# A change to a kernel

A Trainium2 kernel in raw Bass. Each change is traced through the code before it is run; then its result is given, and at the end why.

## The inputs

From the reference program:

~~~python
D_MODEL = 1024
BATCH = 1
SEQ = 1024
DEPTH = 1
DEC_BATCH = 8
DEC_SEQ = 16
PAST_LEN = 1024
CHUNK = 64
D_RNN = 1024
N_LRU_BLOCKS = 16
LRU_BLOCK = D_RNN // N_LRU_BLOCKS
CONV_W = 4
LRU_C = 8.0
SB_HEADS = 4
SB_HEAD_DIM = 128
SB_WIDTH = SB_HEADS * SB_HEAD_DIM
Q_BLOCK = 128
KEY_BLOCK = 128
ML_HEADS = 4
ML_QK_DIM = 64
ML_V_DIM = 128
ML_QK_WIDTH = ML_HEADS * ML_QK_DIM
ML_V_WIDTH = ML_HEADS * ML_V_DIM
N_BRANCH = 3
N_EXPERTS = 32
TOP_K = 4
D_FF = 512
SWIGLU_LIMIT = 7.0
SWIGLU_ALPHA = 1.702
MAX_GROUP_BLOCK = 1024
D_PLE = 256
DN_ALPHA = (2 * DEPTH) ** 0.25
DN_BETA = (8 * DEPTH) ** -0.25
LN_EPS = 1e-5
IN_WIDTHS = (D_RNN, D_RNN, SB_WIDTH, SB_WIDTH, SB_WIDTH, ML_QK_WIDTH, ML_QK_WIDTH,
             ML_V_WIDTH, ML_V_WIDTH, ML_HEADS, ML_HEADS, N_BRANCH * D_MODEL)
N_IN = sum(IN_WIDTHS)
F_GATE_OFF = sum(IN_WIDTHS[:10])
F32 = jnp.float32
kernel_name = 'hybrid_streaming_encoder_step'
~~~

The reference program's inputs, by name, type and shape:

~~~text
x_prompt: float32 [1, 1024, 1024]
x_sample: float32 [8, 16, 1024]
cache_sb_k: float32 [1, 8, 1024, 4, 128]
cache_sb_v: float32 [1, 8, 1024, 4, 128]
state_conv: float32 [1, 8, 3, 1024]
state_lru: float32 [1, 8, 1024]
state_mlstm_c: float32 [1, 8, 4, 64, 128]
state_mlstm_n: float32 [1, 8, 4, 64]
state_mlstm_m: float32 [1, 8, 4]
p_prompt: float32 [1, 1, 1024, 256]
p_sample: float32 [1, 8, 16, 256]
w_in: float32 [1, 1024, 8200]
b_in: float32 [1, 8200]
conv_w: float32 [1, 4, 1024]
conv_b: float32 [1, 1024]
lru_wr: float32 [1, 16, 64, 64]
lru_br: float32 [1, 1024]
lru_wi: float32 [1, 16, 64, 64]
lru_bi: float32 [1, 1024]
lru_lambda: float32 [1, 1024]
ml_norm_g: float32 [1, 512]
w_pa: float32 [1, 1024, 1024]
w_pb: float32 [1, 512, 1024]
w_pc: float32 [1, 512, 1024]
w_out: float32 [1, 1024, 1024]
ln1_g: float32 [1, 1024]
ln1_b: float32 [1, 1024]
router_w: float32 [1, 1024, 32]
router_b: float32 [1, 32]
exp_w1: float32 [1, 32, 1024, 1024]
exp_b1: float32 [1, 32, 1024]
exp_w2: float32 [1, 32, 512, 1024]
exp_b2: float32 [1, 32, 1024]
ple_w: float32 [1, 256, 1024]
ple_gate_w: float32 [1, 1024, 1024]
ple_gate_b: float32 [1, 1024]
ln2_g: float32 [1, 1024]
ln2_b: float32 [1, 1024]
~~~

## The kernel

This version passes the check below. Parts that the changes do not touch are left out, as marked.

~~~python
from contextlib import ExitStack, contextmanager
import numpy as np
import concourse.bass as bass
from concourse import mybir
F32 = mybir.dt.float32
I32 = mybir.dt.int32
U32 = mybir.dt.uint32
F32R = mybir.dt.float32r
ALU = mybir.AluOpType
ACT = mybir.ActivationFunctionType
AX_X = mybir.AxisListType.X
P = 128
D = 1024
DT = D // P
# ... lines 15 to 17 left out
T = TP + TS
NT = T // P
# ... lines 20 to 28 left out
NE, TOPK, FF = 32, 4, 512
FT = FF // P
PLE = 256
# ... lines 32 to 39 left out
SLOTS = 192
NSLOT = T * TOPK + NE * SLOTS
MAXBLK = NSLOT // SLOTS
PIECES = DT + PLE // P
# ... lines 44 to 46 left out
def stage_semaphores(nc):
    owned = []
    def sem(name):
        owned.append(nc.alloc_semaphore(name))
        return owned[-1]
    yield sem
    nc.clear_and_free_semaphores(owned)
    nc.all_engine_barrier()
def bank_pairs(nc, ctx):
    return [ctx.enter_context(nc.psum_tensor(f"banks{2 * i}_{2 * i + 1}", [P, 2, 512], F32)) for i in range(4)]
class WeightStream:
    RAW, WR = 6, 10
    OFFS = (O_MO, O_MQ, O_MV, O_SK, O_SV, O_SQ)
    def __init__(self, nc, ctx, g):
        self.nc = nc
        self.source = g.w_in[0].rearrange("(k p) n -> p k n", p=P)
        raw = ctx.enter_context(nc.sbuf_tensor("w_stream", [P, self.RAW * 512], F32, side="right"))
        hi = ctx.enter_context(nc.sbuf_tensor("w_stream_high", [P, self.WR * 512], F32R, side="right"))
        lo = ctx.enter_context(nc.sbuf_tensor("w_stream_low", [P, self.WR * 512], F32R, side="right"))
        self.raw, self.hi, self.lo = (t[:].rearrange("p (s n) -> p s n", n=512) for t in (raw, hi, lo))
        self.a_raw, self.a_hi, self.a_lo = (t[:, 0:3 * DT * P].rearrange("p (s k c) -> p s k c", s=3, k=DT)
                                            for t in (raw, hi, lo))
        sem = ctx.enter_context(stage_semaphores(nc))
        self.a_in = [sem(f"a_w_in{i}") for i in range(3)]
        self.a_high = sem("a_w_high")
        self.a_split = sem("a_w_split")
        self.a_done = sem("a_proj_done")
        self.v_in = [sem(f"v_w_in{i}") for i in range(self.RAW)]
        self.v_high = sem("v_w_high")
        self.v_split = sem("v_w_split")
        self.v_free = sem("v_w_free")
        self.m_prod = sem("m_prod")
        self.b_prod = sem("b_prod")
# ... lines 80 to 118 left out
def stage_front(nc, g, x_hi, x_lo, stream):
    with ExitStack() as ctx:
        sem = ctx.enter_context(stage_semaphores(nc))
        x = ctx.enter_context(nc.sbuf_tensor("x_tokens", [P, NT, D], F32))
        rows = ctx.enter_context(nc.sbuf_tensor("vector_rows", [P, P], F32))
# ... lines 124 to 131 left out
        turned = sem("x_turned")
# ... lines 133 to 135 left out
        units = [(i, q) for i in range(NT) for q in range(2)]
# ... lines 137 to 241 left out
def stage_lru(nc, g, x_hi, x_lo, stream):
    order = [("x", 0)] + [piece for m in range(DT) for piece in (("x", m + 1), ("g", m)) if piece[1] < DT]
    at = {piece: n for n, piece in enumerate(order)}
    with ExitStack() as ctx:
        sem = ctx.enter_context(stage_semaphores(nc))
        def sb(name, shape, dt=F32):
            return ctx.enter_context(nc.sbuf_tensor(name, shape, dt))
# ... lines 249 to 392 left out
        def _(act):
# ... lines 394 to 406 left out
            def gate_tanh(m):
                for c, (lo, hi) in enumerate(CHUNKS3):
# ... lines 409 to 413 left out
                    for half in range(2):
                        rows, src = slice(64 * half, 64 * half + 64), slice(64 - 64 * half, 128 - 64 * half)
# ... lines 416 to 555 left out
def stage_ml_project(nc, g, x_hi, x_lo, turn, m, stream):
    NBK, R = 6, 3
# ... lines 558 to 560 left out
    with ExitStack() as ctx:
        sem = ctx.enter_context(stage_semaphores(nc))
        def sb(name, shape, dt=F32):
            return ctx.enter_context(nc.sbuf_tensor(name, shape, dt))
# ... lines 565 to 603 left out
        turned = sem("g_turned")
# ... lines 605 to 907 left out
        sem = ctx.enter_context(stage_semaphores(nc))
        def sb(name, shape, dt=F32):
            return ctx.enter_context(nc.sbuf_tensor(name, shape, dt))
# ... lines 911 to 1033 left out
class CacheRing:
    KR, VR = 4, 4
    def __init__(self, nc, ctx, g):
        self.close = ctx.close
        self.units = [(p, half, par) for p in range(NB // 2) for half in (1, 0) for par in range(2)]
        self.kv = [t[0].rearrange("b (j p) h d -> b p j (h d)", p=P) for t in (g.cache_k, g.cache_v)]
        self.kc = ctx.enter_context(nc.sbuf_tensor("cached_k", [P, self.KR, KB // 2, 512], F32, side="right"))
        self.vc = ctx.enter_context(nc.sbuf_tensor("cached_v", [P, self.VR, KB // 2, 512], F32, side="right"))
        sem = ctx.enter_context(stage_semaphores(nc))
        self.k_in = [sem(f"s_k_in{i}") for i in range(self.KR)]
        self.v_in = [sem(f"s_v_in{i}") for i in range(self.VR)]
# ... lines 1045 to 1057 left out
    units = [(h, qb) for h in range(H) for qb in (4, 3, 5, 2, 6, 1, 7, 0)]
    N, LAG, R, WR = len(units), 3, 4, 4
# ... lines 1060 to 1062 left out
        sem = ctx.enter_context(stage_semaphores(nc))
        def sb(name, shape):
            return ctx.enter_context(nc.sbuf_tensor(name, shape, F32))
# ... lines 1066 to 1176 left out
def stage_sb_sample(nc, g, qT, k_new, v_new, cache):
    G, HALF = NB // 2, KB // 2
    phases = [(p, half) for p in range(G) for half in (1, 0)]
    units = cache.units
    F, U, KR, VR = len(phases), len(units), cache.KR, cache.VR
    HW = HALF * P
    with ExitStack() as ctx:
        sem = ctx.enter_context(stage_semaphores(nc))
        def sb(name, shape):
            return ctx.enter_context(nc.sbuf_tensor(name, shape, F32))
# ... lines 1187 to 1464 left out
def stage_mlstm(nc, g, m, ycT, load_ahead):
    U, S_IN, E_M, G_W = range(4)
    A = HD + 1
    with ExitStack() as ctx:
        sem = ctx.enter_context(stage_semaphores(nc))
        def sb(name, shape):
            return ctx.enter_context(nc.sbuf_tensor(name, shape, F32))
# ... lines 1472 to 1827 left out
class MixInputs:
    def __init__(self, nc, ctx, sem, g):
        def sb(name, shape):
            return ctx.enter_context(nc.sbuf_tensor(name, shape, F32))
        self.g = g
        self.xa = sb("xT_then_yaT_chunk", [P, DT, CHUNK3])
        self.wg, self.wp = sb("w_gates", [P, 2, DT, P]), sb("w_proj", [P, 2, DT, P])
        self.x_in = [sem("x_x_in0"), sem("x_x_in1")]
        self.wg_in = [sem(f"x_wg_in{i}") for i in range(2)]
        self.wp_in = [sem(f"x_wp_in{i}") for i in range(2)]
        self.src = ((g.w_pa, DT, 0), (g.w_pb, H, 0), (g.w_pc, H, H))
# ... lines 1839 to 1858 left out
class OutInputs:
    WR = 3
    def __init__(self, nc, ctx, sem, g):
        self.w = ctx.enter_context(nc.sbuf_tensor("w_out_piece", [P, self.WR, 512], F32, side="right"))
        self.w_in = [sem(f"o_w_in{i}") for i in range(self.WR)]
        self.source = g.w_out[0].rearrange("(k p) n -> p k n", p=P)
# ... lines 1865 to 1868 left out
def stage_mix(nc, g, mixT, yb, yc, early, out_early):
    ORDER = [(r, m) for r in (1, 2, 0) for m in range(DT)]
    C, U = len(CHUNKS3), len(ORDER)
    units = [(c, r, m) for c in range(C) for r, m in ORDER]
    NSET, RING = 4, 3
    with ExitStack() as ctx:
        sem = ctx.enter_context(stage_semaphores(nc))
        def sb(name, shape, dt=F32):
            return ctx.enter_context(nc.sbuf_tensor(name, shape, dt))
# ... lines 1878 to 1888 left out
        x_high = sem("x_x_high")
        x_split = sem("x_x_split")
# ... lines 1891 to 1902 left out
        SRC = early.src
        Y_PARTS = {0: (0, yb, 0), 1: (H, yc, 0), DT: (0, xa, 0), 2 * DT: (H, xa, H)}
# ... lines 1905 to 1924 left out
        def _(pe):
            for n, (c, r, m) in enumerate(units):
# ... lines 1927 to 1938 left out
                _, kn, first = SRC[r]
# ... lines 1940 to 1949 left out
        def _(act):
# ... lines 1951 to 1957 left out
            def y_high_part(n):
                c = n // U
                to, src, first = Y_PARTS[n % U]
# ... lines 1961 to 1993 left out
        def _(dve):
# ... lines 1995 to 1999 left out
            def y_low_part(n):
                c = n // U
                to, src, first = Y_PARTS[n % U]
# ... lines 2003 to 2020 left out
            for n, (c, r, m) in enumerate(units):
# ... lines 2022 to 2030 left out
                first = n % U < DT
# ... lines 2032 to 2042 left out
def stage_out(nc, g, mixT, x1T, early, load_ahead):
    R, WR = 3, OutInputs.WR
    w, w_in = early.w, early.w_in
    pieces = [(half, k) for half in range(2) for k in range(DT)]
    with ExitStack() as ctx:
        sem = ctx.enter_context(stage_semaphores(nc))
        def sb(name, shape, dt=F32):
            return ctx.enter_context(nc.sbuf_tensor(name, shape, dt))
# ... lines 2051 to 2060 left out
        w_split = sem("o_w_split")
# ... lines 2062 to 2077 left out
        turned = sem("o_turned")
# ... lines 2079 to 2083 left out
        def _(sp):
# ... lines 2085 to 2088 left out
            for i in range(NT):
# ... lines 2090 to 2092 left out
                src = xp[i] if i < NT - 1 else g.x_sample.rearrange("b t d -> (b t) d")
                sp.dma_start(x[:, i % R, :], src).then_inc(x_in[i % R], 16)
                if i == 0:
                    for a, v in enumerate((g.ln1_g, g.ln1_b)):
                        sp.dma_start(norm[:, a, :], v.broadcast_to([P, D])).then_inc(norm_in, 16)
# ... lines 2098 to 2100 left out
        def _(pe):
            def turn(i):
# ... lines 2103 to 2106 left out
                for half in range(2):
# ... lines 2108 to 2113 left out
                    last.then_inc(turned, 1)
            for i in range(NT + 2):
                if i < NT:
                    pe.wait_ge(m_split, i + 1)
                    for half in range(2):
# ... lines 2119 to 2122 left out
                        for k in range(DT):
                            if i == 0:
                                pe.wait_ge(w_split, half * DT + k + 1)
# ... lines 2126 to 2133 left out
        def _(dve):
            def mix_low_part(i):
                dve.wait_ge(m_high, i + 1)
                nc.vector.tensor_tensor(m_lo[:, i % 2], mixT[:, :, i * P:(i + 1) * P], m_hi[:, i % 2].bitcast(F32),
                                        ALU.subtract).then_inc(m_split, 1)
            def w_low_part(n):
# ... lines 2140 to 2142 left out
                nc.vector.tensor_tensor(w_lo[:, k, cols], w[:, n % WR, :], w_hi[:, k, cols].bitcast(F32),
                                        ALU.subtract).then_inc(w_split, 1)
# ... lines 2145 to 2176 left out
        def _(act):
            def move(i):
                for half in range(2):
                    n = 2 * i + half
                    act.wait_ge(turned, n + 1)
                    nc.scalar.copy(x1T[:, 4 * half:4 * half + 4, i * P:(i + 1) * P],
                                   g.bank[4 + n % 4][:].rearrange("p (k t) -> p k t", k=4)).then_inc(moved, 1)
            def mix_high_part(i):
                if i >= 2:
                    act.wait_ge(prod, 2 * i - 2)
                nc.scalar.copy(m_hi[:, i % 2], mixT[:, :, i * P:(i + 1) * P]).then_inc(m_high, 1)
            mix_high_part(0)
            for n, (half, k) in enumerate(pieces):
                act.wait_ge(w_in[n % WR], 16 * (n // WR + 1))
                nc.scalar.copy(w_hi[:, k, half * 512:(half + 1) * 512], w[:, n % WR, :]).then_inc(w_high, 1)
            mix_high_part(1)
            for i in range(NT + 1):
# ... lines 2194 to 2203 left out
                if i >= 1:
                    act.dma_start(g.x1_d[(i - 1) * P:i * P, :], x[:, (i - 1) % R, :]).then_inc(x1_out[(i - 1) % R], 16)
# ... lines 2206 to 2209 left out
            act.dma_start(g.x1_d[T:T + 1, :], zero[:]).then_inc(zero_out, 16)
# ... lines 2211 to 2214 left out
        def _(pool):
            pool.memset(zero[:], 0.0).then_inc(zero_ready, 1)
            pool.wait_ge(norm_in, 32)
            for i in range(NT - 1):
                pool.wait_ge(hat_ready, i + 1)
# ... lines 2220 to 2225 stand in the diff
            return ctx.enter_context(nc.sbuf_tensor(name, shape, F32))
        self.g = g
        self.rw, self.rb = sb("router_w_sb", [P, DT, NE]), sb("router_bias", [P, NE])
        self.wr, self.p_tok = sb("ple_w_piece", [P, PIECES, 512]), sb("p_tokens", [P, 3, PLE])
        self.rw_in = sem("t_rw_in")
        self.w_in = [sem(f"t_w_in{i}") for i in range(PIECES)]
        self.p_in = [sem(f"t_p_in{i}") for i in range(3)]
    def load_piece(self, sp, n):
        half, k = n // PIECES, n % PIECES
# ... lines 2235 to 2238 left out
        rows = self.g.p_prompt[0, 0, i * P:(i + 1) * P, :] if i < NT - 1 else self.g.p_sample[0].rearrange(
            "b t d -> (b t) d")
# ... lines 2241 to 2248 left out
def stage_route(nc, g, x1T, early):
    R = 3
    rw, rb, wr, p_tok, rw_in, w_in, p_in = (early.rw, early.rb, early.wr, early.p_tok, early.rw_in, early.w_in,
                                            early.p_in)
    with ExitStack() as ctx:
        sem = ctx.enter_context(stage_semaphores(nc))
        def sb(name, shape, dt=F32):
            return ctx.enter_context(nc.sbuf_tensor(name, shape, dt))
# ... lines 2257 to 2272 left out
        before = sb("picked_before_tile", [P, NT + 1, NE])
# ... lines 2274 to 2288 left out
        x1 = sb("x1_rows", [P, R, 512])
# ... lines 2290 to 2296 left out
        table_f = spare[:, 2 * SLOTS:4 * SLOTS].rearrange("b (a s) -> b a s", a=2)
        SLOT_ROWS = ((0, P), (P, SLOTS - P))
# ... lines 2299 to 2303 left out
        table_cast = sem("t_table_cast")
        table_turned = sem("t_table_turned")
# ... lines 2306 to 2308 left out
        w_split = sem("t_w_split")
        w_free = sem("t_w_free")
        x_high = sem("t_x_high")
        x_split = sem("t_x_split")
# ... lines 2313 to 2342 left out
        prod = sem("t_prod")
        biased = sem("t_biased")
# ... lines 2345 to 2353 stand in the diff
                i, half = units[n]
                if n >= R:
                    sp.wait_ge(res_out[n % R], 16 * (n // R))
                sp.dma_start(x1[:, n % R, :], g.x1_d[i * P:(i + 1) * P, half * 512:(half + 1) * 512]
                             ).then_inc(x1_in[n % R], 16)
            for a in range(3):
                sp.dma_start(b2_raw[a * NE:(a + 1) * NE, :], g.exp_b2[0]).then_inc(b2_in, 16)
            sp.dma_start(bg[:], g.ple_gate_b.broadcast_to([P, D])).then_inc(bg_in, 16)
# ... lines 2362 to 2364 left out
            for n in range(R):
                load_rows(n)
# ... lines 2367 to 2369 left out
            for n in range(PIECES, 2 * PIECES):
                sp.wait_ge(w_split, n - PIECES + 1)
                early.load_piece(sp, n)
# ... lines 2373 to 2383 stand in the diff
            pool.wait_ge(b2_clear, 1)
            pool.memset(b2_p[:].bitcast(F32), 0.0).then_inc(b2_clear, 1)
# ... lines 2386 to 2391 left out
            pool.iota(bid[:], pattern=[[1, MAXBLK]], base=0, channel_multiplier=0,
# ... lines 2393 to 2398 left out
            pool.memset(g.table[:], T).then_inc(table_clear, 1)
            pool.wait_ge(fill_out, 16)
# ... lines 2401 to 2407 stand in the diff
                    pool.indirect_dma_start(
# ... lines 2409 to 2414 stand in the diff
                pe.wait_ge(gate_m_split, 1)
                for i in range(NT):
                    if i == NT - 1:
                        pe.wait_ge(gate_T_ready, 1)
                    last = nc.tensor.transpose(g.bank[6 + i // 4 % 2][0:3 * NE, i % 4 * P:(i % 4 + 1) * P],
                                               gate_p[:, i, :], g.ident[:])
# ... lines 2421 to 2455 left out
            for n, (i, half) in enumerate(units):
                pe.wait_ge(x_split, n + 1)
# ... lines 2458 to 2460 left out
                for k in range(PIECES):
                    if i == 0:
                        pe.wait_ge(w_split, half * PIECES + k + 1)
                    if k < DT:
                        out, hi, lo, first, final = gate, x_hi[:, n % 2, k, :], x_lo[:, n % 2, k, :], k == 0, k == DT - 1
                    else:
# ... lines 2467 to 2469 left out
                        out, first, final = proj, k == DT, k == PIECES - 1
# ... lines 2471 to 2473 left out
                    if n == NT - 1 and k < PIECES - 1:
                        last.then_inc(w_free, 1)
                last.then_inc(prod, 1)
                if n == 1:
# ... lines 2478 to 2482 left out
                                     start=True, stop=True).then_inc(rank_prod, 1)
                    turn_gates()
# ... lines 2485 to 2495 stand in the diff
                i, half = units[n]
                if n >= 2:
                    act.wait_ge(prod, n - 1)
                nc.scalar.copy(x_hi[:, n % 2], x1T[:, :, i * P:(i + 1) * P]).then_inc(x_high, 1)
            def weight_high(n):
                act.wait_ge(w_in[n % PIECES], 16 * (n // PIECES + 1))
                if n >= PIECES:
                    if n < 2 * PIECES - 1:
                        act.wait_ge(w_free, n - PIECES + 1)
                    else:
                        act.wait_ge(prod, NT)
                nc.scalar.copy(w_hi[:, n % PIECES, :], wr[:, n % PIECES, :]).then_inc(w_high, 1)
# ... lines 2508 to 2511 left out
            for c, (lo, hi) in enumerate(CHUNKS3):
                act.wait_ge(logit_sum, c + 1)
                nc.scalar.copy(lgT[:, lo:hi], g.bank[3 + c][0:NE, 0:CHUNK3]).then_inc(logit_moved, 1)
# ... lines 2515 to 2523 left out
            nc.scalar.copy(b2_hi[:], b2_raw[:]).then_inc(b2_high, 1)
            act.wait_ge(b2_clear, 2)
            nc.scalar.copy(b2_p[0:2 * NE, :], b2_raw[0:2 * NE, :]).then_inc(b2_split, 1)
# ... lines 2527 to 2535 left out
            for n, (i, half) in enumerate(units):
# ... lines 2537 to 2541 left out
                if n == NT - 2:
                    for m in range(PIECES, 2 * PIECES):
                        weight_high(m)
                act.wait_ge(res_ready, n + 1)
                act.dma_start(g.residual_d[i * P:(i + 1) * P, cols], x1[:, n % R, :]).then_inc(res_out[n % R], 16)
                if n == 0:
                    for half in range(2):
                        cols = slice(half * 512, (half + 1) * 512)
                        act.dma_start(g.residual_d[T:T + P, cols], pT_hi[:, half, 0:512].bitcast(F32)
                                      ).then_inc(pad_out, 16)
# ... lines 2552 to 2559 stand in the diff
            def link(ins):
                count[0] += 1
                ins.then_inc(step, 1)
                dve.wait_ge(step, count[0])
            def rows_low(n):
                i, half = units[n]
                dve.wait_ge(x_high, n + 1)
                nc.vector.tensor_tensor(x_lo[:, n % 2], x1T[:, :, i * P:(i + 1) * P], x_hi[:, n % 2].bitcast(F32),
                                        ALU.subtract).then_inc(x_split, 1)
            def weight_low(n):
                dve.wait_ge(w_high, n + 1)
                nc.vector.tensor_tensor(w_lo[:, n % PIECES, :], wr[:, n % PIECES, :],
                                        w_hi[:, n % PIECES, :].bitcast(F32), ALU.subtract).then_inc(w_split, 1)
# ... lines 2573 to 2593 left out
            def pick():
# ... lines 2595 to 2604 left out
                nc.vector.tensor_tensor(g.gates[:].rearrange("p (i k) -> p i k", k=TOPK), top[:, :, 0:TOPK],
                                        top[:, :, 0:1].broadcast_to([P, NT, TOPK]),
                                        ALU.subtract).then_inc(diff_ready, 1)
# ... lines 2608 to 2627 left out
                nc.vector.tensor_tensor(b2_p[2 * NE:3 * NE, :], b2_raw[2 * NE:3 * NE, :],
                                        b2_hi[2 * NE:3 * NE, :].bitcast(F32), ALU.subtract).then_inc(b2_split, 1)
# ... lines 2630 to 2658 left out
            def set_control():
                link(nc.vector.tensor_tensor(cmp[:], upto.unsqueeze(1).broadcast_to([P, MAXBLK, NE]),
                                             bid[:].unsqueeze(2).broadcast_to([P, MAXBLK, NE]), ALU.is_le))
                link(nc.vector.tensor_reduce(ctl_f[:, 1:], cmp[:], AX_X, ALU.add))
                link(nc.vector.tensor_scalar(ctl_f[:, 1:], ctl_f[:, 1:], float(NE - 1), None, ALU.min))
                link(nc.vector.tensor_scalar(bid[:, 0::2], bid[:, 0::2], upto[:, NE - 1:NE], None, ALU.is_lt))
# ... lines 2665 to 2670 stand in the diff
                nc.vector.tensor_copy(g.b1T[:, :, 0:FT], turned[:, :, 0:FT]).then_inc(b1_moved, 1)
                nc.vector.tensor_scalar(g.b1T[:, :, FT:], turned[:, :, FT:], 1.0, None, ALU.add).then_inc(b1_moved, 1)
            def cast_table():
                dve.wait_ge(table_in, 16)
                words = table_rows.rearrange("b (s a) -> b a s", a=2)
                nc.vector.tensor_copy(table_f[:, 0, :], words[:, 0, :].bitcast(I32))
                nc.vector.tensor_copy(table_f[:, 1, :], words[:, 1, :]).then_inc(table_cast, 1)
            def keep_table():
                dve.wait_ge(table_clear, 3)
                dve.wait_ge(table_turned, 4)
                for r, (lo, rows) in enumerate(SLOT_ROWS):
                    tokens = g.bank[0][0:rows, r * 64:r * 64 + MAXBLK]
                    if r:
                        nc.vector.tensor_scalar(g.table[rows:2 * rows, :, r], tokens, 2.0, 1.0, ALU.mult, ALU.add)
                        nc.vector.tensor_scalar(g.table[0:rows, :, r], tokens, 2.0, None, ALU.mult
                                                ).then_inc(tokens_moved, 1)
                    else:
                        nc.vector.tensor_copy(g.table[0:rows, :, r], tokens).then_inc(tokens_moved, 1)
                    nc.vector.tensor_scalar(unused[0:rows, :], tokens, T - 0.5, None, ALU.is_gt).then_inc(unused_ready, 1)
                    dve.wait_ge(unused_ready, r + 1)
                    dve.wait_ge(tokens_moved, 2 * r + 1)
                    nc.vector.scalar_tensor_tensor(out=g.table[0:rows, :, 2 + r], in0=unused[0:rows, :],
# ... lines 2693 to 2698 stand in the diff
            rows_low(0)
            for n in range(PIECES):
                weight_low(n)
            rows_low(1)
            for c in range(5):
# ... lines 2704 to 2706 left out
                nc.vector.tensor_tensor(pT_lo[:, :, part],
                                        g.bank[6 + c % 2][:].rearrange("p (k t) -> p k t", k=2)[:, :, 0:n * P],
                                        pT_hi[:, :, part].bitcast(F32), ALU.subtract).then_inc(p_moved, 1)
            move_b1()
            pick()
            for n in range(len(units)):
# ... lines 2713 to 2716 left out
                if n == NT - 2:
                    for m in range(PIECES, 2 * PIECES):
                        weight_low(m)
                if n == 3:
                    count_blocks()
                if n == 4:
# ... lines 2723 to 2731 stand in the diff
    HF = FF // 2
    HALF_D = DT // 2
    K_ORDER = [k for q in range(HALF_D) for k in (q, q + HALF_D)]
    GLU_LIMIT = float(np.float32(7.0 / (1.0 + np.exp(-1.702 * 7.0))))
    OUTS = ((6, 1, 0), (7, 1, 1), (4, 0, 0), (5, 0, 1))
    with ExitStack() as ctx:
# ... lines 2738 to 2744 stand in the diff
        w1_hi = sb("expert_w1_high", [P, 2, DT, 2, HF], F32R)
        w2_hi = sb("expert_w2_high", [P, FT, D], F32R)
        b1T, table, gate_table = g.b1T, g.table, g.gate_table
# ... lines 2748 to 2755 stand in the diff
        low = sb("low_part_and_bias", [P, 2, 2, SLOTS])
        act_t = sb("expert_act", [P, 2, SLOTS])
        act_p = sb("expert_act_parts", [P, FT, 2 * SLOTS], F32R)
        act_hi, act_r1 = act_p[:, :, 0:SLOTS], act_p[:, :, S0:S0 + 2 * S1]
# ... lines 2760 to 2770 stand in the diff
        t_high = sem("e_t_high")
        t_moved = sem("e_t_moved")
        w1_high = sem("e_w1_high")
        w1_split = sem("e_w1_split")
# ... lines 2775 to 2786 left out
        y_ready = sem("e_y_ready")
        y_free = sem("e_y_free")
        y_left = sem("e_y_left")
        y_low = sem("e_y_low")
# ... lines 2791 to 2803 left out
        def w1_chunk(tile, f):
            return tile[:, f // 2, :, :, f % 2 * P:(f % 2 + 1) * P]
        @block.sync
        def _(sp):
            def load_w1(e, pair):
                src = g.exp_w1[0][bass.ds(e, 1)].rearrange("o (k p) n -> p (o k) n", p=P)
                for part in range(2):
                    lo = part * FF + pair * HF
                    sp.dma_start(w1[:, pair, :, part, :], src[:, :, lo:lo + HF]).then_inc(w1_in[pair], 16)
            def load_w2(e):
# ... lines 2814 to 2827 stand in the diff
            sp.wait_ge(w1_split, 2)
            load_w1(e, 0)
            sp.wait_ge(w1_all_split, 1)
            load_w1(e, 1)
            def step(n, par, ahead):
# ... lines 2833 to 2836 left out
                if ahead == 2:
                    e2 = expert_of(sp, n + 2)
                    sp.wait_ge(w1_split, 3 * n + 5)
# ... lines 2840 to 2844 left out
        def _(pool):
            def wait(semaphore, value):
                pool.wait_ge(semaphore, value)
                pool.nop().then_inc(waits_passed, 1)
            def gather(n):
                pool.tensor_copy(idx[:], table[:, bass.ds(n, 1), 0:2].rearrange("p o r -> p (o r)")
                                 ).then_inc(idx_ready, 1)
                wait(idx_ready, n + 1)
                pool.indirect_dma_start(
                    out=xg[:], out_offset=None, in_=g.x1_d,
                    in_offset=bass.IndirectOffsetOnAxis(ap=idx[:, 0:1], axis=0)).then_inc(xg_in, 16)
                pool.indirect_dma_start(
                    out=xg_rest[:], out_offset=None, in_=g.x1_d.rearrange("t (a d) -> (t a) d", a=2),
                    in_offset=bass.IndirectOffsetOnAxis(ap=idx[:, 1:2], axis=0)).then_inc(xg_in, 16)
            def keep_codes(n):
                pool.tensor_copy(out_idx[:], table[:, bass.ds(n, 1), 2:4].rearrange("p o r -> p (o r)")
                                 ).then_inc(codes_kept, 1)
                wait(codes_kept, n + 1)
            def w1_last_low_part(m):
                wait(w1_high, 4 * m + FT)
                pool.tensor_tensor(w1_chunk(w1_lo, FT - 1), w1_chunk(w1, FT - 1),
                                   w1_chunk(w1_hi, FT - 1).bitcast(F32), ALU.subtract).then_inc(w1_last_split, 1)
# ... lines 2867 to 2877 stand in the diff
                    if ahead == 2:
                        gather(n + 2)
# ... lines 2880 to 2882 left out
                for r, (lo, rows) in enumerate(ROWS):
                    pool.indirect_dma_start(
                        out=g.residual_d, out_offset=bass.IndirectOffsetOnAxis(ap=out_idx[0:rows, r:r + 1], axis=0),
                        in_=y[0:rows, r, :], in_offset=None, compute_op=ALU.add).then_inc(y_out, 16)
                wait(y_out, 32 * n + 32)
                pool.nop().then_inc(y_left, 1)
# ... lines 2889 to 2907 stand in the diff
                    if f < FT - 1:
                        pe.wait_ge(w1_split, 3 * n + f + 1)
# ... lines 2910 to 2945 left out
                            last.then_inc(y_ready, 1)
            each_block(pe, step)
# ... lines 2948 to 2957 stand in the diff
                nc.scalar.copy(xgT[:, par, q::HALF_D, 0, :],
                               g.bank[q % 2][:, 0:2 * SLOTS].rearrange("p (k s) -> p k s", k=2)).then_inc(t_high, 1)
# ... lines 2960 to 2964 left out
            def step(n, par, ahead):
                n4 = 4 * n
                for f in range(FT):
# ... lines 2968 to 2978 left out
                    nc.scalar.copy(w2_hi[:, f, :], w2[:, f, :]).then_inc(w2_high, 1)
                    act.wait_ge(act_ready, n4 + f + 1)
                    nc.scalar.copy(act_hi[:, f, :], act_t[:, f % 2, :]).then_inc(act_high, 1)
# ... lines 2982 to 2987 left out
                act.wait_ge(y_left, n + 1)
# ... lines 2989 to 2998 left out
                    w1_high_part(FT - 1, n + 1)
            each_block(act, step)
# ... lines 3001 to 3006 stand in the diff
            def rows_low_part(par, m, q):
                dve.wait_ge(t_high, 4 * m + q + 1)
                hi, lo = (xgT[:, par, q::HALF_D, a, :] for a in range(2))
                nc.vector.tensor_tensor(lo, g.bank[q % 2][:, 0:2 * SLOTS].rearrange("p (k s) -> p k s", k=2),
                                        hi.bitcast(F32), ALU.subtract).then_inc(t_moved, 1)
# ... lines 3012 to 3016 left out
            def step(n, par, ahead):
# ... lines 3018 to 3025 left out
                for f in range(FT):
# ... lines 3027 to 3040 left out
                    nc.vector.tensor_tensor(w2_lo[:, f, :], w2[:, f, :],
                                            w2_hi[:, f, :].bitcast(F32), ALU.subtract).then_inc(w2_split, 1)
# ... lines 3043 to 3060 left out
def stage_combine(nc, g):
    with ExitStack() as ctx:
        sem = ctx.enter_context(stage_semaphores(nc))
        def sb(name, shape):
            return ctx.enter_context(nc.sbuf_tensor(name, shape, F32))
# ... lines 3066 to 3080 left out
        y_out = sem("k_y_out")
        block = ctx.enter_context(nc.Block())
        @block.sync
        def _(sp):
            for i in range(NT):
                sp.dma_start(res[:, i, :], g.residual_d[i * P:(i + 1) * P, :]).then_inc(res_in[i], 16)
                if i == 0:
                    for a, v in enumerate((g.ln2_g, g.ln2_b)):
                        sp.dma_start(norm[:, a, :], v.broadcast_to([P, D])).then_inc(norm_in, 16)
            yp = g.o_y_p[0].rearrange("(i p) d -> i p d", p=P)
            for i in range(NT):
                sp.wait_ge(y_ready, i + 1)
                dst = yp[i] if i < NT - 1 else g.o_y_s.rearrange("b t d -> (b t) d")
                sp.dma_start(dst, res[:, i, :]).then_inc(y_out, 16)
            sp.wait_ge(y_out, 16 * NT)
# ... lines 3096 to 3133 left out
def build_program(nc, i, o):
# ... lines 3135 to 3143 left out
    g.x1_d = nc.dram_tensor("x1_scratch", (T + 1, D), F32).ap()
# ... lines 3145 to 3151 left out
    g.table_d = nc.dram_tensor("slot_table_scratch", (NSLOT, 2), I32).ap()
    with ExitStack() as ctx:
        def sb(name, shape, dt=F32):
            return ctx.enter_context(nc.sbuf_tensor(name, shape, dt))
        g.pair = bank_pairs(nc, ctx)
        g.bank = [g.pair[i // 2][:, i % 2, :] for i in range(8)]
        g.ident, g.eps = sb("ident", [P, P]), sb("ln_eps", [P, 1])
        g.gates = sb("expert_gates", [P, NT * TOPK])
        g.ctl = sb("loop_control", [P, 1 + MAXBLK], I32)
# ... lines 3161 to 3166 stand in the diff
            g.ones, g.neg_ones, g.tri_neg, g.tri_before = (
                tb(n, [P, P]) for n in ("ones", "neg_ones", "tri_neg", "tri_before"))
            g.strict, g.strict_s, g.causal, g.causal_s = (
# ... lines 3170 to 3177 left out
            with ExitStack() as early:
                m = Shared()
                with ExitStack() as attend:
                    with ExitStack() as split:
                        x_hi = split.enter_context(nc.sbuf_tensor("xT_high", [P, DT, T], F32R, side="right"))
                        x_lo = split.enter_context(nc.sbuf_tensor("xT_low", [P, DT, T], F32R, side="right"))
# ... lines 3184 to 3203 left out
                ycT = late.enter_context(nc.sbuf_tensor("ycT", [P, H, T], F32))
                sem = early.enter_context(stage_semaphores(nc))
                mix_early = MixInputs(nc, late, sem, g)
                with ExitStack() as recur:
                    def rb(name, shape):
                        return recur.enter_context(nc.sbuf_tensor(name, shape, F32))
# ... lines 3210 to 3222 stand in the diff
        stage_combine(nc, g)
def kernel(**inputs):
    import concourse.bacc as bacc
    from concourse.bass_utils import run_bass_kernel_spmd
    names = ("x_prompt", "x_sample", "cache_sb_k", "cache_sb_v", "state_conv", "state_lru", "state_mlstm_c",
             "state_mlstm_n", "state_mlstm_m", "p_prompt", "p_sample", "w_in", "b_in", "conv_w", "conv_b",
             "lru_wr", "lru_br", "lru_wi", "lru_bi", "lru_lambda", "ml_norm_g", "w_pa", "w_pb", "w_pc", "w_out",
             "ln1_g", "ln1_b", "router_w", "router_b", "exp_w1", "exp_b1", "exp_w2", "exp_b2", "ple_w",
             "ple_gate_w", "ple_gate_b", "ln2_g", "ln2_b")
    shapes = ((1, TP, D), (NB, LS, D), (1, 1, TP, H, HD), (1, 1, TP, H, HD), (1, 1, CW - 1, D), (1, 1, D),
# ... lines 3233 to 3242 left out
~~~

## The check

Each version is built for the chip and then run in the instruction-level simulator with its race detector on. The run must end, and the outputs must be finite and agree with the reference within bounds. A version can fail by a data race, a semaphore race, a deadlock, NaN or inf, wrong values, a read of memory that it has not written, or a refusal by the build. The simulator fills memory that was never written with NaN and refuses most reads of bytes that still belong to an earlier tile. The race detector takes semaphore waits and drains, with what follows from them, as order. Queue order serves between TensorE's matmuls and transposes, except in the row-tile case below; on another engine it does not order a compute instruction's write after an earlier compute instruction's read, whatever the distance. It also counts as data races, when nothing orders them, two engines on one PSUM bank and 32-partition quadrant, reads included; two matmuls from different row tiles of one tiling mode into one bank and quadrant; and two Pool instructions in which different Q7 cores both read or both write the same 16 partitions, the cores being counted from each operand's start partition. A wait on an engine's compute instruction covers its earlier compute instructions. Most reads of SBUF or PSUM bytes last written under another tensor's name are refused, padding included.

## Change 1, to the kernel above

~~~diff
--- before.py
+++ after.py
@@ -2220,6 +2220,15 @@
                 pool.tensor_tensor(x[:, i % R, :], x[:, i % R, :], norm[:, 0, :], ALU.mult).then_inc(scaled, 1)
                 pool.wait_ge(scaled, i + 1)
                 pool.tensor_tensor(x[:, i % R, :], x[:, i % R, :], norm[:, 1, :], ALU.add).then_inc(x1_ready, 1)
+class FirstBlock:
+    def __init__(self, sem, g):
+        rows = g.rows[:]
+        self.w1 = rows[:, 0:8 * D].rearrange("p (c k a n) -> p c k a n", c=2, k=DT, a=2)
+        self.xg, self.xg_rest = rows[:, 8 * D:9 * D], rows[:, 4 * D:4 * D + D // 2]
+        self.xg_in = sem("e_xg_in")
+        self.idx_ready = sem("e_idx_ready")
+        self.w1_in = [sem(f"e_w1_first_in{f}") for f in range(2)]
+        self.res_out = [sem(f"t_res_out{i}") for i in range(3)]
 class RouteInputs:
     def __init__(self, nc, ctx, sem, g):
         def sb(name, shape):
@@ -2345,9 +2354,12 @@
         sig_ready = sem("t_sig_ready")
         mul_ready = sem("t_mul_ready")
         res_ready = sem("t_res_ready")
-        res_out = [sem(f"t_res_out{i}") for i in range(R)]
+        res_out = g.first.res_out
+        ctl_ready = sem("t_ctl_ready")
+        tables_kept = sem("t_tables_kept")
         block = ctx.enter_context(nc.Block())
         units = [(i, half) for half in range(2) for i in range(NT)]
+        TABLE_AT = 13
         @block.sync
         def _(sp):
             def load_rows(n):
@@ -2373,11 +2385,23 @@
             for i in range(3, NT):
                 sp.wait_ge(p_turned, (i - 3) // 2 + 1)
                 early.load_p(sp, i)
-            for n in range(R, len(units)):
+            for n in range(R, TABLE_AT + 2):
                 load_rows(n)
             sp.wait_ge(scattered, 16 * NT * TOPK)
             sp.dma_start(table_rows.bitcast(I32), g.table_d.rearrange("(b s) o -> b (s o)", s=SLOTS)
                          ).then_inc(table_in, 16)
+            for n in range(TABLE_AT + 2, len(units)):
+                load_rows(n)
+            sp.wait_ge(ctl_ready, 1)
+            sp.wait_ge(x_split, len(units))
+            sp.wait_ge(x_high, len(units))
+            e = sp.value_load(g.ctl[0:1, 1:2], min_val=0, max_val=NE - 1)
+            src = g.exp_w1[0][bass.ds(e, 1)].rearrange("o (k p) n -> p (o k) n", p=P)
+            for f, landed in enumerate(g.first.w1_in):
+                for part in range(2):
+                    lo = part * FF + f * P
+                    sp.dma_start(g.first.w1[:, 0, :, part, f * P:(f + 1) * P], src[:, :, lo:lo + P]
+                                 ).then_inc(landed, 16)
         @block.gpsimd
         def _(pool):
             pool.memset(gate_T[:].bitcast(F32), 0.0).then_inc(b2_clear, 1)
@@ -2401,7 +2425,6 @@
             pool.wait_ge(ids_ready, 2)
             pool.wait_ge(dest_ready, 1)
             pool.wait_ge(gates_kept, 1)
-            pool.wait_ge(w_split, 2 * PIECES)
             for i in range(NT):
                 for k in range(TOPK):
                     c = i * TOPK + k
@@ -2409,6 +2432,17 @@
                         out=g.table_d, out_offset=bass.IndirectOffsetOnAxis(ap=dest[:, c:c + 1], axis=0),
                         in_=code[:, i, k, :], in_offset=None).then_inc(scattered, 16)
             pool.wait_ge(scattered, 16 * NT * TOPK)
+            pool.wait_ge(tables_kept, 1)
+            pool.tensor_copy(g.idx[:], g.table[:, 0, 0:2]).then_inc(g.first.idx_ready, 1)
+            pool.wait_ge(g.first.idx_ready, 1)
+            pool.wait_ge(x_split, len(units))
+            pool.wait_ge(x_high, len(units))
+            pool.indirect_dma_start(
+                out=g.first.xg, out_offset=None, in_=g.x1_d,
+                in_offset=bass.IndirectOffsetOnAxis(ap=g.idx[:, 0:1], axis=0)).then_inc(g.first.xg_in, 16)
+            pool.indirect_dma_start(
+                out=g.first.xg_rest, out_offset=None, in_=g.x1_d.rearrange("t (a d) -> (t a) d", a=2),
+                in_offset=bass.IndirectOffsetOnAxis(ap=g.idx[:, 1:2], axis=0)).then_inc(g.first.xg_in, 16)
         @block.tensor
         def _(pe):
             def turn_gates():
@@ -2485,11 +2519,13 @@
                     bias_rows(0)
                 if n:
                     bias_rows(n)
-            pe.wait_ge(table_cast, 1)
-            for a in range(2):
-                for r, (lo, rows) in enumerate(SLOT_ROWS):
-                    nc.tensor.transpose(g.bank[a][0:rows, r * 64:r * 64 + MAXBLK], table_f[:, a, lo:lo + rows],
-                                        g.ident[0:MAXBLK, 0:MAXBLK]).then_inc(table_turned, 1)
+                if n == TABLE_AT + 1:
+                    pe.wait_ge(table_cast, 1)
+                    for a in range(2):
+                        for r, (lo, rows) in enumerate(SLOT_ROWS):
+                            nc.tensor.transpose(g.bank[a][0:rows, r * 64:r * 64 + MAXBLK],
+                                                table_f[:, a, lo:lo + rows], g.ident[0:MAXBLK, 0:MAXBLK]
+                                                ).then_inc(table_turned, 1)
         @block.scalar
         def _(act):
             def rows_high(n):
@@ -2552,8 +2588,6 @@
                         act.dma_start(g.residual_d[T + P:T + SLOTS, cols],
                                       pT_hi[0:SLOTS - P, half, 0:512].bitcast(F32)).then_inc(pad_out, 16)
             act.wait_ge(pad_out, 64)
-            for s in res_out:
-                act.wait_ge(s, 16 * (2 * NT // R))
         @block.vector
         def _(dve):
             count = [0]
@@ -2665,6 +2699,7 @@
                 link(nc.vector.tensor_reduce(ctl_f[:, 0:1], bid[:, 0::2], AX_X, ALU.add))
                 link(nc.vector.tensor_scalar(ctl_f[:, 0:1], ctl_f[:, 0:1], 1.0, None, ALU.subtract))
                 link(nc.vector.tensor_copy(g.ctl[:], ctl_f[:]))
+                dve.nop().then_inc(ctl_ready, 1)
             def move_b1():
                 dve.wait_ge(b1_turned, 1)
                 turned = g.bank[1][:, 0:2 * P].rearrange("p (e f) -> p e f", e=NE)
@@ -2693,6 +2728,8 @@
                                                    scalar=place_of[0:rows, r:r + 1], in1=tokens, op0=ALU.mult,
                                                    op1=ALU.add).then_inc(tokens_moved, 1)
                     dve.wait_ge(tokens_moved, 2 * r + 2)
+                    if r:
+                        dve.nop().then_inc(tables_kept, 1)
                 nc.vector.tensor_copy(g.gate_table[:, :, 0], g.bank[1][:, 0:MAXBLK])
                 for lo in (0, SLOTS - P):
                     nc.vector.tensor_copy(g.gate_table[lo:lo + SLOTS - P, :, 1], g.bank[1][0:SLOTS - P, 64:64 + MAXBLK])
@@ -2723,9 +2760,10 @@
                     place()
                 if n == 5:
                     set_control()
-                if n == 2 * NT - 2:
+                if n == TABLE_AT:
                     cast_table()
-            keep_table()
+                if n == TABLE_AT + 1:
+                    keep_table()
 def stage_experts(nc, g):
     S0, S1 = P, SLOTS - P
     ROWS = ((0, S0), (S0, S1))
@@ -2738,7 +2776,7 @@
         sem = ctx.enter_context(stage_semaphores(nc))
         def sb(name, shape, dt=F32):
             return ctx.enter_context(nc.sbuf_tensor(name, shape, dt))
-        w1 = sb("expert_w1", [P, 2, DT, 2, HF])
+        w1, xg = g.first.w1, g.first.xg
         w2 = sb("expert_w2", [P, FT, D])
         w1_lo = sb("expert_w1_low", [P, 2, DT, 2, HF], F32R)
         w2_lo = sb("expert_w2_low", [P, FT, D], F32R)
@@ -2748,8 +2786,7 @@
         b1 = sb("expert_b1", [P, 2, DT])
         gate = sb("slot_gates", [P, 2, 2])
         out_idx = sb("slot_rows_out", [P, 2], I32)
-        idx = sb("slot_tokens", [P, 2], I32)
-        xg = sb("slot_rows", [P, D])
+        idx = g.idx
         xg_rest = sb("slot_rows_rest", [P, D // 2])
         xgT = sb("slot_rowsT", [P, 2, DT, 2, SLOTS], F32R)
         hid = sb("gate_and_up", [P, 2, 2, SLOTS])
@@ -2760,11 +2797,11 @@
         act_lo = (act_p[:, :, SLOTS + S1:], act_p[:, :, SLOTS:SLOTS + S1])
         y = sb("expert_y", [P, 2, D])
         gate_picked = sem("e_gate_picked")
-        idx_ready = sem("e_idx_ready")
+        idx_ready, xg_in = g.first.idx_ready, g.first.xg_in
         codes_kept = sem("e_codes_kept")
         b1_picked = sem("e_b1_picked")
-        xg_in, y_out = (sem(f"e_{n}") for n in ("xg_in", "y_out"))
-        w1_first_in = sem("e_w1_first_in")
+        y_out = sem("e_y_out")
+        w1_first_high = sem("e_w1_first_high")
         w1_in = [sem(f"e_w1_in{pair}") for pair in range(2)]
         w2_in = sem("e_w2_in")
         t_ready = sem("e_t_ready")
@@ -2814,14 +2851,7 @@
                 sp.dma_start(w2[:], g.exp_w2[0][bass.ds(e, 1)].rearrange("o (k p) n -> p (o k) n", p=P)
                              ).then_inc(w2_in, 16)
             e = expert_of(sp, 0)
-            src = g.exp_w1[0][bass.ds(e, 1)].rearrange("o (k p) n -> p (o k) n", p=P)
-            for f, landed in enumerate((w1_first_in, w1_in[0])):
-                if f:
-                    sp.wait_ge(w1_first_in, 32)
-                for part in range(2):
-                    lo = part * FF + f * P
-                    sp.dma_start(w1[:, 0, :, part, f * P:(f + 1) * P], src[:, :, lo:lo + P]).then_inc(landed, 16)
-            sp.wait_ge(xg_in, 32)
+            sp.wait_ge(t_ready, 4)
             load_w1(e, 1)
             load_w2(e)
             e = expert_of(sp, 1)
@@ -2867,11 +2897,12 @@
                 wait(w1_last_split, m + 1)
                 wait(w1_split, 3 * m + 3)
                 pool.nop().then_inc(w1_all_split, 1)
-            gather(0)
             pool.nop().then_inc(y_left, 1)
             pool.wait_ge(t_ready, 4)
             gather(1)
             w1_last_low_part(0)
+            for s in g.first.res_out:
+                pool.wait_ge(s, 16 * (2 * NT // 3))
             def step(n, par, ahead):
                 if ahead:
                     wait(t_ready, 4 * n + 8)
@@ -2889,19 +2920,19 @@
             each_block(pool, step)
         @block.tensor
         def _(pe):
-            def turn_rows(m, q):
+            def turn_rows(m, q, rest=xg_rest):
                 pe.wait_ge(xg_in, 32 * m + 32)
                 pe.wait_ge(t_moved, 4 * m + q + 1)
                 turned = g.bank[q % 2][:, 0:2 * SLOTS].rearrange("p (k s) -> p k s", k=2)
                 for k in range(2):
                     f = q + k * HALF_D
                     nc.tensor.transpose(turned[:, k, 0:S0], xg[:, f * P:(f + 1) * P], g.ident[:])
-                nc.tensor.transpose(turned[:, :, S0:SLOTS], xg_rest[:, q * P:(q + 1) * P], g.ident[:]
+                nc.tensor.transpose(turned[:, :, S0:SLOTS], rest[:, q * P:(q + 1) * P], g.ident[:]
                                     ).then_inc(t_ready, 1)
             for s, credits in ((t_moved, 2), (h_free, 2), (y_free, 4)):
                 nc.tensor.nop().then_inc(s, credits)
             for q in range(4):
-                turn_rows(0, q)
+                turn_rows(0, q, g.first.xg_rest)
             def step(n, par, ahead):
                 n4 = 4 * n
                 for f in range(FT):
@@ -2948,10 +2979,17 @@
         @block.scalar
         def _(act):
             def w1_high_part(f, m):
+                if f < 2 and isinstance(m, int):
+                    act.wait_ge(g.first.w1_in[f], 32)
+                elif f < 2:
+                    act.wait_ge(w1_in[0], 32 * m)
+                else:
+                    act.wait_ge(w1_in[1], 32 * m + 32)
                 if f == 0 and isinstance(m, int):
-                    act.wait_ge(w1_first_in, 32)
-                else:
-                    act.wait_ge(w1_in[f // 2], 32 * m + 32)
+                    nc.scalar.copy(w1_chunk(w1_hi, 0)[:, :, 0, :], w1_chunk(w1, 0)[:, :, 0, :]
+                                   ).then_inc(w1_first_high, 1)
+                    nc.scalar.copy(w1_chunk(w1_hi, 0)[:, :, 1, :], w1_chunk(w1, 0)[:, :, 1, :]).then_inc(w1_high, 1)
+                    return
                 nc.scalar.copy(w1_chunk(w1_hi, f), w1_chunk(w1, f)).then_inc(w1_high, 1)
             def rows_high_part(par, m, q):
                 act.wait_ge(t_ready, 4 * m + q + 1)
@@ -3001,6 +3039,15 @@
         @block.vector
         def _(dve):
             def w1_low_part(f, m4):
+                if f == 0 and isinstance(m4, int):
+                    dve.wait_ge(w1_first_high, 1)
+                    nc.vector.tensor_tensor(w1_chunk(w1_lo, 0)[:, :, 0, :], w1_chunk(w1, 0)[:, :, 0, :],
+                                            w1_chunk(w1_hi, 0)[:, :, 0, :].bitcast(F32), ALU.subtract)
+                    dve.wait_ge(w1_high, 1)
+                    nc.vector.tensor_tensor(w1_chunk(w1_lo, 0)[:, :, 1, :], w1_chunk(w1, 0)[:, :, 1, :],
+                                            w1_chunk(w1_hi, 0)[:, :, 1, :].bitcast(F32), ALU.subtract
+                                            ).then_inc(w1_split, 1)
+                    return
                 dve.wait_ge(w1_high, m4 + f + 1)
                 nc.vector.tensor_tensor(w1_chunk(w1_lo, f), w1_chunk(w1, f), w1_chunk(w1_hi, f).bitcast(F32),
                                         ALU.subtract).then_inc(w1_split, 1)
@@ -3161,6 +3208,7 @@
         g.table = sb("slot_table", [P, MAXBLK, 4], I32)
         g.gate_table = sb("slot_gate_table", [P, MAXBLK, 2])
         g.b1T = sb("expert_b1T", [P, NE, D // P])
+        g.idx = sb("slot_tokens", [P, 2], I32)
         with ExitStack() as trunk:
             def tb(name, shape):
                 return trunk.enter_context(nc.sbuf_tensor(name, shape, F32))
@@ -3210,13 +3258,15 @@
                     m.qz, m.kT, m.k_tok = ycT, rb("ml_kT", [P, 2, T]), rb("ml_k", [P, NT, 256])
                     m.v_aug, m.o_gate = rb("ml_v", [P, NT, H, HD + 1]), rb("ml_o", [P, NT, 512])
                     stage_mlstm(nc, g, m, ycT, mix_early.load_ahead)
-                xT = early.enter_context(nc.sbuf_tensor("xT", [P, DT, T], F32, side="right"))
+                g.rows = ctx.enter_context(nc.sbuf_tensor("xT_then_expert_w1", [P, DT * T], F32, side="right"))
+                xT = g.rows[:].rearrange("p (k t) -> p k t", k=DT)
                 with ExitStack() as pieces:
                     out_early = OutInputs(nc, pieces, sem, g)
                     stage_mix(nc, g, xT, qT, ycT, mix_early, out_early)
                     late.close()
                     sem = early.enter_context(stage_semaphores(nc))
                     route = RouteInputs(nc, early, sem, g)
+                    g.first = FirstBlock(ctx.enter_context(stage_semaphores(nc)), g)
                     stage_out(nc, g, xT, xT, out_early, route.load_ahead)
                 stage_route(nc, g, xT, route)
         stage_experts(nc, g)
~~~

### Trace

1. Hunks in order.
   - `FirstBlock`: views on `g.rows` (`w1`, `xg`, `xg_rest`), semaphores `xg_in`, `idx_ready`, two `w1_in`, three `res_out`.
   - Route: `res_out = g.first.res_out`; new `ctl_ready`, `tables_kept`, `TABLE_AT = 13`.
   - Route sync: the table load moves to after row 14; two chunks of the first w1 are loaded.
   - Route Pool: the `w_split` wait goes; idx copy and two gathers are added.
   - Route PE: table transposes into banks 0 and 1 move to n = 14.
   - Route ScalarE: the final `res_out` waits are removed.
   - Route VectorE: nops on `ctl_ready` and `tables_kept`; `cast_table` at 13, `keep_table` at 14.
   - Experts: w1, xg and idx come from outside; first loads and `gather(0)` go; Pool waits on `res_out`; first chunk split into halves; first w1 waits renumbered.
   - Program: `g.idx` and `g.rows` live in the outer `ctx`.

2. Geometry of `g.rows`. TP = 1024 and TS = 8·16 = 128, so T = 1152, NT = 9, and the row is 8·1152 = 9216 floats = 9·D. `w1` takes 0..8191, `xg` 8192..9215, `xg_rest` 4096..4607. The c stride of w1 is 8·2·256 = 4096, so `xg_rest` lies on w1 pair 1. The first loads fill only pair 0: f = 0 columns 0..127, f = 1 columns 128..255, both parts. Does `load_w1(e, 1)` overwrite `xg_rest` early? `sp.wait_ge(t_ready, 4)` stands before it, and the fourth `t_ready` is the transpose with q = 3. Closed.

3. Are w1 and xg written while xT is still read? The SP loads and Pool gathers wait for `x_split` and `x_high` at 18, the counts of the last `rows_low(17)` and `rows_high(17)`. Any logits matmul on x1T precedes the units on PE; `act.wait_ge(prod, n - 1)` before `rows_high(17)` needs prod 16, and matmuls complete in order. The bytes keep one tensor name throughout. Closed for the printed readers.

4. Table timing. SP loads rows 3..14; row 14 waits for `res_out[2]` at 64, the store of unit 11. Then it waits for the scatters and loads the table. VectorE reaches `cast_table` at the end of n = 13, for which row 13 is loaded. PE waits for `table_cast` after its unit 14; VectorE's unit 14 needs row 14, already loaded. Rows 15..17 follow the table load. No cycle shows.

   Removed `w_split` wait: does the table load still follow the weights' last reads? Unit 11's store follows `res_ready` 12 on VectorE, which comes after `weight_low` at n = 7. Thus SP at the table load is past `w_split` 20. Whether the scatters' sources needed that wait cannot be seen, as those allocations are left out.

   Banks 0 and 1 are now written inside the loop. The banks of `gate` and `proj` are in left-out lines, so this point decides nothing.

5. `ctl_ready`: the last `link` waits for its own step before the nop, so `g.ctl` is complete for `value_load`. `tables_kept`: at r = 1 VectorE waits for `tokens_moved` 4, after which columns 0 and 1 are complete: r = 0 fills column 0, r = 1 writes partitions 64..127 and 0..63 of column 1. Pool then copies [P, 2] int32 into `g.idx`, waits for `idx_ready` 1 and gathers. `gather(1)` later waits for 2. Closed.

6. Expert w1 counts. Prelude f = 0 and 1 wait for 32 on their own first-block semaphores, one pair of DMAs each. Pair 1 waits for 32 on `w1_in[1]`. For the second block, f < 2 waits for `w1_in[0]` at 32·1, which the first `load_w1(e, 0)` on that semaphore supplies. Matches.
   The split chunk: ScalarE raises `w1_first_high` after part 0 and `w1_high` after part 1; VectorE takes them in that order and raises `w1_split` once. A wait on the second `tensor_tensor` covers the first. `sp.wait_ge(w1_split, 2)` still protects pair 0. Closed.

7. Does the new `t_ready` wait cycle with ScalarE's prelude? `load_w1(e, 1)` needs all four transposes, whose later ones need `t_moved`, hence ScalarE's `rows_high_part`. If ScalarE took f = 2 before these rows it would hang; its prelude order is in left-out lines. Nothing printed shows that order. `gather(0)` also incremented `waits_passed` once through `wait`; its consumer, if any, is not shown either.

8. Removed `res_out` waits. The stores are `act.dma_start(g.residual_d[...], x1[:, n % R, :]).then_inc(res_out[n % R], 16)`, 18 of them, six per slot. `load_rows(n)` waits for the store of n − 3, which covers stores 0..14. Stores 15, 16 and 17 are awaited by nobody in route; formerly `act.wait_ge(s, 96)` did that before the stage closed.
   DRAM side: Pool waits for 16·(18 // 3) = 96 on each before `each_block`, so accumulating scatters into `residual_d` come after the stores. That side closes.

9. SBUF side: `x1 = sb("x1_rows", [P, R, 512])` belongs to route's ExitStack and is released when route ends, with stores 15..17 possibly still reading its 6 KiB. Does anything make the expert stage wait? The block end and `nc.all_engine_barrier()` bring engines together; a DMA issued from ScalarE finishes on the SDMA engines, and the Trainium skill's DMA page gives the completion semaphore as the ordering available. `pad_out` is a different DMA's semaphore, and a later completion says nothing about an earlier DMA.

10. What is written over those bytes? Expert tensors are allocated after trunk and early have closed, so they start lower: w2 16 KiB, w1_lo 32, w2_lo 16, w1_hi 32, w2_hi 16 = 112 KiB; `xg_rest` 2, xgT 24, `low` 3, act_t 1.5, act_p 6, y 8 and others carry this to about 160 KiB, nearly all contiguous. Route stands on trunk, early (wr alone 20 KiB, p_tok 3) and its own w_hi, w_lo (20 each), x_hi, x_lo (8 each) and the picked-expert tensors. The exact address of `x1_rows` depends on left-out allocations, but an address above the expert span would require about 160 KiB below it; the visible pieces and plausible others put it inside.

11. Which expert writes come after the Pool's wait? Pool executes `gather(1)` and `w1_last_low_part(0)` before it. ScalarE's w1_hi and xgT copies, VectorE's low parts and SP's `load_w2` depend on `w1_in`, `t_ready`, `w1_high`, none of which follows `res_out`. `pool.nop().then_inc(y_left, 1)` is also issued before it, so the printed y credit does not carry it. Thus a write into the old `x1_rows` bytes by these paths is unordered with the last stores' reads.

12. Stack order: `g.rows` moves to `ctx` on the right side while `OutInputs` pieces are placed after it and released first. `g.idx` is allocated before trunk. Net expert space is unchanged: 36 KiB moved from left to right. Nothing refused is visible.

13. Weighing. Counts, table handoff and first-block aliasing close. The remaining fault is the released `x1_rows` under three unawaited stores; it is an ordering fault on any schedule where the addresses overlap, and overlap is likely though not fully provable from printed allocations. Hidden banks and prelude order rank below it. The forecast is a data race at the start of the expert stage.

Verdict before the run: it fails with a data race (chance of passing: 42 in 100).

### Result

The version failed with a data race.

~~~text
RaceCondition: Single-core race (core 0)
WRITE(expert_y) without proper synchronization with prior op READ(x1_rows) that updates t_res_out0 to 96, but this WRITE only waited on t_res_out0 >= 80 since its last clear or decrement (50 increments before that are not counted). The prior op is SDMA packets on HWDGE queue of Activation (qActDynamicHW) engines 0,1,2,3,4,5,6,7,8,9,10,11,12,13,14,15 (#29 on engine 0).
Prior Instruction I-15714 : ACT DMACopy wait:S[t_res_ready]>=16 out=[dt.float32@residual_scratch_set+786944:[[1024, 128], [1, 512]]] in=[dt.float32@x1_rows_set:[[1536, 128], [1, 512]]] queue=qActDynamicHW mode=Copy oob_is_err=True cce_op=AluOpType.bypass single_packet=False ant_dge_precooked=True  update:S[t_res_out0]+=16
Current Instruction I-17781 : ACT Activation wait:S[e_y_ready]>=R[Activation_tmp_17692] out=[dt.float32@expert_y_set+1024:[[2048, 64], [1, 512]]] in=[dt.float32@banks6_7_set+65536:[[1024, 64], [1, 512]], 0, dt.float32@slot_gates_set+257:[[4, 64], [1, 1]], 0] func=ActivationFunctionType.Copy  update:S[e_y_low]++1
~~~

## Trying a fix

Step 11 found it, with steps 8 and 9: the store of unit 15 brings `t_res_out0` to 96 while reading `x1_rows`; ScalarE knows only 80 when it writes `expert_y`. The `y_left` credit must follow Pool's waits for 96, so it carries all three slots to y's writers.

~~~diff
--- before.py
+++ after.py
@@ -2898,10 +2898,10 @@
                 wait(w1_split, 3 * m + 3)
                 pool.nop().then_inc(w1_all_split, 1)
+            for s in g.first.res_out:
+                pool.wait_ge(s, 16 * (2 * NT // 3))
             pool.nop().then_inc(y_left, 1)
             pool.wait_ge(t_ready, 4)
             gather(1)
             w1_last_low_part(0)
-            for s in g.first.res_out:
-                pool.wait_ge(s, 16 * (2 * NT // 3))
             def step(n, par, ahead):
                 if ahead:
~~~

`act.wait_ge(y_left, n + 1)` now cannot pass in block 0 before all 18 stores have landed. The counts stay the same, and the stores need nothing from the expert stage, so no cycle arises. The reported overlap puts `x1_rows` past the first 2 KiB of `expert_y`, the last tensor printed. The remaining risk is a VectorE write of y in left-out lines without a `y_left` wait, or a later hidden fault; passing is likely. Chance of passing: 85 in 100.

The patched version passed the check.

The run confirms that the patch cures the fault in the simulator; it was not run on a chip. Pool's `gather(1)` and `w1_last_low_part(0)` now also follow the stores, which this fault does not require. Moving only the nop, to just after the three waits, would leave those two ahead of the waits. The forecast's doubt about VectorE's writes of y rested on left-out lines; the passing run shows no race there.

## Why change 1 failed

Before the change, route's ScalarE waited for all three `res_out` semaphores before the stage closed, so `x1_rows` was released only after its last stores. The rule that decides: a DMA is known to have finished reading its source once its completion semaphore has its full count, and a credit passes on only the waits issued before it. The first half comes from the Trainium skill's DMA page, the second from the order of Pool's lines.

A chip has the same unordered write; the matmuls before it make corruption unlikely in practice (not run).

The trace in hindsight. The verdict was right. Steps 8 and 9 found the three unawaited stores (15 to 17) reading `x1_rows`; step 11 supplied the deciding point, that the first `y_left` credit is issued before Pool's wait.

The counts hold: 18 stores, six per slot, 96 per semaphore, `x1_rows` at 6 KiB.

Step 11 also suspected the w1_hi and xgT copies, the low parts and `load_w2`. The patch adds no wait to these paths for the first block, and the patched version passes.

The last clause of step 9 is false as a general statement: within one ring, a later packet's write comes after an earlier packet's read, so a later completion can show that an earlier read is over. `pad_out` still orders nothing here, because its stores are issued at `n == 0`, before stores 15 to 17. Step 10's address overlap rested on left-out allocations and is settled by the message, which places it at y. Steps 4 and 7 left banks 0 and 1 and the prelude order open; the patched version settles both for the simulator.

To carry over. When a wait on DMA stores moves past the release of their source buffer into another stage, check that every writer into that space is ordered after the wait. A credit issued before the wait on the same queue does not give that order; one issued after it does.
